# A change to a kernel

A Trainium2 kernel in raw Bass. Each change is traced through the code before it is run; then its result is given, and at the end why.

## The inputs

From the reference program:

~~~python
D_MODEL = 1024
BATCH = 1
SEQ = 256
DEPTH = 2
DEC_BATCH = 8
DEC_SEQ = 1
PAST_LEN = 2048
PAGE_SIZE = 128
N_A = DEPTH // 2
N_B = DEPTH - N_A
PLE_DIM = 256
CONV_W = 31
N_HEADS = 16
QK_NOPE = 64
QK_ROPE = 32
V_HEAD = 64
Q_LORA = 384
KV_LORA = 256
ROPE_THETA = 10000.0
SCALE = 1.0 / math.sqrt(QK_NOPE + QK_ROPE)
N_GROUPS = 4
EXPERTS_PER_GROUP = 8
N_EXPERTS = N_GROUPS * EXPERTS_PER_GROUP
TOP_K = 2
EXPERT_FF = 512
MOE_BLOCK = 128
Q_BLOCK = 128
EPS = 1e-6
kernel_name = 'yoco_conformer_mla_hmoe_step'
~~~

The reference program's inputs, by name, type and shape:

~~~text
x_prompt: float32 [1, 256, 1024]
x_sample: float32 [8, 1, 1024]
cache_conv: float32 [1, 8, 30, 1024]
cache_latent: float32 [160, 128, 256]
cache_kpe: float32 [160, 128, 32]
page_table: int32 [8, 16]
p_prompt: float32 [2, 1, 256, 256]
p_sample: float32 [2, 8, 1, 256]
g_mix: float32 [2, 1024]
g_ffn: float32 [2, 1024]
g_ple: float32 [2, 1024]
g_final: float32 [1024]
conv_w_in: float32 [1, 1024, 2048]
conv_b_in: float32 [1, 2048]
conv_w_dw: float32 [1, 31, 1024]
conv_b_dw: float32 [1, 1024]
conv_ln_g: float32 [1, 1024]
conv_ln_b: float32 [1, 1024]
conv_w_out: float32 [1, 1024, 1024]
conv_b_out: float32 [1, 1024]
g_kv_in: float32 [1024]
w_dkv: float32 [1024, 256]
g_kv_lat: float32 [256]
w_kr: float32 [1024, 32]
w_uk: float32 [256, 16, 64]
w_uv: float32 [256, 16, 64]
w_dq: float32 [1, 1024, 384]
g_q_lat: float32 [1, 384]
w_uq: float32 [1, 384, 1536]
w_o: float32 [1, 1024, 1024]
w_group: float32 [2, 1024, 4]
b_group: float32 [2, 4]
w_inner: float32 [2, 1024, 4, 8]
b_inner: float32 [2, 4, 8]
w_exp_gate: float32 [2, 32, 1024, 512]
w_exp_up: float32 [2, 32, 1024, 512]
w_exp_down: float32 [2, 32, 512, 1024]
w_ple_gate: float32 [2, 1024, 1024]
b_ple_gate: float32 [2, 1024]
w_ple_proj: float32 [2, 256, 1024]
~~~

## The kernel

This version passes the check below. Parts that the changes do not touch are left out, as marked.

~~~python
from contextlib import ExitStack
import concourse.bass as bass
from concourse import mybir
import numpy as np
F32 = mybir.dt.float32
BF16 = mybir.dt.bfloat16
I32 = mybir.dt.int32
U32 = mybir.dt.uint32
ALU = mybir.AluOpType
ACT = mybir.ActivationFunctionType
AX = mybir.AxisListType
P = 128
D = 1024
DC = D // P
SEQ = 256
NB = 8
T = SEQ + NB
TILES = [(0, P), (P, P), (SEQ, NB)]
# ... lines 19 to 21 left out
CW = 31
CTX = CW - 1
H = 16
NOPE, ROPE, VH = 64, 32, 64
QL, KL = 384, 256
QC, KC = QL // P, KL // P
# ... lines 28 to 30 left out
TOPK = 2
# ... lines 32 to 35 left out
SLOT = 32
MAX_OVER = T * TOPK // SLOT
MOST_MORE = (T - 1) // SLOT
PER = P // SLOT
# ... lines 40 to 44 left out
PLE_SLOT = 2
# ... lines 46 to 62 left out
STEPS = (CW + PER - 1) // PER
SHIFT = SEQ + PER * (STEPS - 1)
NEG = -1e30
# ... lines 66 to 73 left out
NCONST = _at
VEC = {"g_mix": 0, "g_ffn": 16, "g_ple": 32, "g_final": 48, "b_in": 56, "b_dw": 72, "ln_g": 80, "ln_b": 88,
       "b_out": 96, "g_kv_in": 104, "b_ple": 112, "g_lat": 128, "g_q": 128 + KC}
NVEC = 128 + KC + QC
def constants():
# ... lines 79 to 85 left out
    diagonal = np.where(i[None, :] <= i[:, None], 0.0, NEG)
    put("mask", slice(None), np.concatenate([diagonal, np.zeros((P, P)), diagonal], axis=1))
    pos = np.concatenate([np.arange(SEQ), np.full(NB, PAST)]).astype(np.float32)
    half = ROPE // 2
# ... lines 90 to 109 left out
class Count:
    def __init__(self, ctx, nc, name):
        self.sem = ctx.enter_context(nc.semaphore(name))
        self.base = 0
    def at(self, n):
        return self.base + n
    def ended(self, n):
        self.base += n
def setup_state(nc, ctx):
    s = Names()
    def sb(name, shape, dt=F32):
        return ctx.enter_context(nc.sbuf_tensor(name, shape, dt))
    def sem(name, layer):
        return ctx.enter_context(nc.semaphore(f"{name}{layer}"))
    s.const = sb("const", [P, NCONST])
    s.ones = sb("ones", [P, P])
    s.vec = sb("vec", [P, NVEC])
    s.hT = sb("hT", [P, DC, T])
    s.uT = sb("uT", [P, DC, T])
    s.router = sb("router", [P, 2, DC, G + E])
    s.gain = sb("gain", [P, 2, DC])
    s.rbias = sb("rbias", [P, 2, G + E])
    s.pT = sb("pT", [P, 2, PLE // P, T])
    s.rstd = sb("rstd", [P, T])
    s.eps = sb("eps", [P, 1])
    s.area = sb("area", [P, AREA])
    s.ring = s.area[:, 0:RING].rearrange("p (a n) -> p a n", a=2)
    s.w_ple = s.area[:, RING:AREA].rearrange("p (k n) -> p k n", n=D)
    s.ps = ctx.enter_context(nc.psum_tensor("ps", [P, 8, 512], F32))
    s.turned = Count(ctx, nc, "turned")
    s.turned_out_dve = Count(ctx, nc, "turned_out_dve")
    s.turned_out_act = Count(ctx, nc, "turned_out_act")
# ... lines 142 to 144 left out
    s.squares_act = Count(ctx, nc, "squares_act")
    s.squares_dve = Count(ctx, nc, "squares_dve")
    s.sums = Count(ctx, nc, "sums")
# ... lines 148 to 165 left out
    s.conv_mm = Count(ctx, nc, "conv_mm")
    s.conv_sig = Count(ctx, nc, "conv_sig")
    s.conv_z = Count(ctx, nc, "conv_z")
    s.conv_acc = Count(ctx, nc, "conv_acc")
    s.conv_diag = Count(ctx, nc, "conv_diag")
    s.conv_moved_act = Count(ctx, nc, "conv_moved_act")
    s.conv_moved_dve = Count(ctx, nc, "conv_moved_dve")
# ... lines 173 to 178 left out
    s.vec_in = Count(ctx, nc, "vec_in")
    s.gain_in = Count(ctx, nc, "gain_in")
    s.const_in = Count(ctx, nc, "const_in")
    s.ones_ready = Count(ctx, nc, "ones_ready")
# ... lines 183 to 189 stand in the diff
    s.taps_in = Count(ctx, nc, "taps_in")
    s.summed = Count(ctx, nc, "summed")
    s.router_ready = Count(ctx, nc, "router_ready")
    s.wout_in = Count(ctx, nc, "wout_in")
# ... lines 194 to 199 left out
    s.scaled = Count(ctx, nc, "scaled")
# ... lines 201 to 211 left out
    s.conv_tap = Count(ctx, nc, "conv_tap")
# ... lines 213 to 223 left out
    s.head_exp = Count(ctx, nc, "head_exp")
    s.head_p = Count(ctx, nc, "head_p")
    s.head_turned = Count(ctx, nc, "head_turned")
    s.head_pt = Count(ctx, nc, "head_pt")
# ... lines 228 to 234 stand in the diff
        ov.up, ov.acted, ov.gated = sem("ov_up", layer), sem("ov_acted", layer), sem("ov_gated", layer)
        ov.h_ready = sem("ov_h_ready", layer)
        ov.down, ov.y_ready = sem("ov_down", layer), sem("ov_y_ready", layer)
# ... lines 238 to 248 left out
def col(s, name, rows=slice(None)):
    a, n = CONST[name]
    return s.const[rows, a:a + n]
def chained(engine, count):
    made = [0]
    def link(instruction):
        made[0] += 1
        instruction.then_inc(count.sem, 1)
        engine.wait_ge(count.sem, count.at(made[0]))
    link.made = made
    return link
def turn(pe, s, g, pieces, banks=4):
    if g >= banks:
        sem = (s.turned_out_dve, s.turned_out_act)[g % 2]
        pe.wait_ge(sem.sem, (g - banks) // 2 + 1)
    for src, at in pieces:
# ... lines 265 to 267 left out
        last = pe.transpose(s.ps[0:m, 8 - banks + g % banks, at:at + n], src, col(s, "ident", slice(0, n))[:, 0:n])
    last.then_inc(s.turned.sem, 1)
def turned_copy(nc, engine, s, g, copies, banks=4, on_act=None):
    on_act = g % 2 == 1 if on_act is None else on_act
    engine.wait_ge(s.turned.sem, g + 1)
    bank = s.ps[:, 8 - banks + g % banks, :]
    for dst, src in copies:
        if not on_act:
            last = nc.vector.tensor_copy(dst, src(bank))
        else:
            last = nc.scalar.copy(dst, src(bank))
    last.then_inc((s.turned_out_dve, s.turned_out_act)[g % 2].sem, 1)
def cols_of(m, n, at=0):
    return lambda bank: bank[0:m, at:at + n]
# ... lines 282 to 293 stand in the diff
    n = Names()
    rstd = s.rstd if rstd is None else rstd
    squares_act, squares_dve, sums_at = s.squares_act.at(0), s.squares_dve.at(0), s.sums.at(1)
    rooted, inverted, normed = s.rooted.at(1), s.inverted.at(1), s.normed.at(1)
    s.squares_act.ended((chunks + 1) // 2)
    s.squares_dve.ended(chunks // 2)
    s.sums.ended(1)
    s.rooted.ended(1)
    s.inverted.ended(1)
    s.normed.ended(chunks)
    def squares_on_act():
        for c in range(0, chunks, 2):
            nc.scalar.activation(sq[:, c, :], src[:, c, :], ACT.Square).then_inc(s.squares_act.sem, 1)
    def squares_on_dve():
        for c in range(1, chunks, 2):
            nc.vector.tensor_tensor(sq[:, c, :], src[:, c, :], src[:, c, :], ALU.mult)\
                .then_inc(s.squares_dve.sem, 1)
    def sums(pe):
        for c in range(chunks):
            if c % 2 == 0:
                pe.wait_ge(s.squares_act.sem, squares_act + c // 2 + 1)
            else:
                pe.wait_ge(s.squares_dve.sem, squares_dve + c // 2 + 1)
            last = pe.matmul(s.ps[:, bank, 0:T], s.ones[:], sq[:, c, :], start=(c == 0), stop=(c == chunks - 1))
        last.then_inc(s.sums.sem, 1)
    def root_on_act(act):
        act.wait_ge(s.sums.sem, sums_at)
        root(nc, s, rstd, bank, chunks * P).then_inc(s.rooted.sem, 1)
    def apply(dve):
        dve.wait_ge(s.rooted.sem, rooted)
        nc.vector.reciprocal(rstd[:], rstd[:]).then_inc(s.inverted.sem, 1)
        dve.wait_ge(s.inverted.sem, inverted)
        for c in range(chunks):
            nc.vector.scalar_tensor_tensor(out=dst[:, c, :], in0=src[:, c, :],
                                           scalar=s.vec[:, gain + c:gain + c + 1], in1=rstd[:],
                                           op0=ALU.mult, op1=ALU.mult).then_inc(s.normed.sem, 1)
    n.squares_on_act, n.squares_on_dve, n.sums, n.root_on_act, n.apply = \
        squares_on_act, squares_on_dve, sums, root_on_act, apply
    n.inverted = inverted
    n.ready = lambda c: normed + c
    return n
def conv_stage(nc, s, io, ctxT):
    with ExitStack() as ctx:
        def sb(name, shape):
            return ctx.enter_context(nc.sbuf_tensor(name, shape, F32))
        z = sb("z", [P, DC, CTX + T])
        acc = sb("conv_acc_sb", [P, DC, T])
# ... lines 341 to 343 left out
        part = sb("sample_part", [P, DC, NB])
        tap_rows, tail, last_rows = rows[0:CW, :], rows[0:CTX, :], late[0:NB, :]
        vec_rows = odd[:, 0, :].rearrange("p (a q) -> p a q", a=2)
        moved = late[:, :].rearrange("p (q c k) -> p q c k", q=PER, c=DC)
        ring = s.ring[:, :, :].rearrange("p a n -> p (a n)")
        w_in = ring[:, 0:DC * 2 * D].rearrange("p (k n) -> p k n", k=DC)
        w_out = ring[:, DC * 2 * D:DC * 3 * D].rearrange("p (k n) -> p k n", k=DC)
        xin = s.w_ple[:, 0:3, :]
# ... lines 352 to 366 stand in the diff
        chunk = [1, 0, 3, 2, 5, 4, 7, 6]
        for c in chunk:
            first.append(([(xin[0:n, i, c * P:(c + 1) * P], t0) for i, (t0, n) in enumerate(TILES)],
                          [(s.hT[:, c, :], cols_of(P, T))]))
        first.append(([(vec_rows[:, 0, :], 0), (vec_rows[0:NVEC - P, 1, :], P)], [(s.vec[:], cols_of(P, NVEC))]))
        for half in range(2):
            first.append(([(tap_rows[:, (4 * half + c) * P:(4 * half + c + 1) * P], c * CW) for c in range(4)],
                          [(s.taps[:, 4 * half:4 * half + 4, :].rearrange("p c k -> p (c k)"),
                            cols_of(P, 4 * CW))]))
        side = []
        for c in range(DC):
            side.append(([(ctx_rows[:, i, c * P:(c + 1) * P], 120 * i) for i in range(2)],
                         [(ctxT[:, c, :], cols_of(P, NB * CTX))]))
        for i in range(2):
            for k in range(PLE // P):
                side.append(([(pin[0:n, i, j, k * P:(k + 1) * P], t0) for j, (t0, n) in enumerate(TILES)],
# ... lines 383 to 389 stand in the diff
            @block.sync
            def _(sp):
                sp.dma_start(col(s, "ident"), io["constants"][:, 0:P]).then_inc(s.ident_in.sem, 16)
                sp.dma_start(xin[:, 0:2, :], io["x_prompt"][0].rearrange("(i p) d -> p i d", p=P))\
                    .then_inc(s.setup_in.sem, 16)
                sp.dma_start(xin[0:NB, 2, :], io["x_sample"].rearrange("b s d -> (b s) d"))\
                    .then_inc(s.setup_in.sem, 16)
                for dst, src in ((vec_rows[:, 0, :], io["vectors"][0:P]),
# ... lines 398 to 404 stand in the diff
                    early.append((pin[:, i, 0:2, :], io["p_prompt"][i, 0].rearrange("(i p) d -> p i d", p=P)))
# ... lines 406 to 415 stand in the diff
                    for dst, src in (
                            (s.router[:, i, :, 0:G], io["w_group"][i].rearrange("(k p) g -> p k g", p=P)),
                            (s.router[:, i, :, G:G + E], io["w_inner"][i].rearrange("(k p) g e -> p k (g e)", p=P)),
                            (s.rbias[:, i, 0:G], io["b_group"][i:i + 1, :].broadcast_to([P, G])),
# ... lines 420 to 425 stand in the diff
                first_up(sp, s, io, 0, 0)
                first_up(sp, s, io, 0, 1)
# ... lines 428 to 443 stand in the diff
                for k in range(18):
                    pe.matmul(s.ps[:, 3, 0:P], s.ones[:], s.ones[:], start=True, stop=True)
                pe.wait_ge(s.ident_in.sem, s.ident_in.at(16))
                pe.wait_ge(s.setup_in.sem, s.setup_in.at(32))
                for k in range(DC):
                    turn(pe, s, g0 + k, first[k][0])
                pe.wait_ge(s.vec_in.sem, s.vec_in.at(32))
                turn(pe, s, g0 + DC, first[DC][0])
# ... lines 452 to 516 stand in the diff
                        .then_inc(s.conv_sig.sem, 1)
                def evict(i):
# ... lines 519 to 530 stand in the diff
                        act.wait_ge(s.turned_out_act.sem, (g0 + k + 1) // 2)
                        c = chunk[k]
                        nc.scalar.activation(squares[:, c, :], s.hT[:, c, :], ACT.Square).then_inc(s.squares_act.sem, 1)
# ... lines 534 to 540 stand in the diff
                for p, q in blocks:
# ... lines 542 to 570 stand in the diff
                G_ = nc.gpsimd
                for half in (s.turned_out_dve, s.turned_out_act):
                    pool.wait_ge(half.sem, (g1 + len(side) + (half is s.turned_out_dve)) // 2)
                ctx4 = ctxT[:].rearrange("p c (b k) -> p c b k", k=CTX)
                G_.tensor_tensor(ctx4, ctx4, s.taps[:, :, 0:CTX].rearrange("p c (a k) -> p c a k", a=1)
                                 .broadcast_to([P, DC, NB, CTX]), ALU.mult).then_inc(s.ctx_tapped.sem, 1)
# ... lines 577 to 583 left out
            def _(dve):
                link = chained(dve, s.dve)
                V = nc.vector
                def diagonal(i):
# ... lines 588 to 604 stand in the diff
                V.memset(z[:, :, 0:CTX], 0.0).then_inc(s.conv_pad.sem, 1)
                for k in range(0, len(first), 2):
                    turned_copy(nc, dve, s, g0 + k, first[k][1])
                    if k < DC:
                        dve.wait_ge(s.turned_out_dve.sem, (g0 + k) // 2 + 1)
                        c = chunk[k]
                        V.tensor_tensor(squares[:, c, :], s.hT[:, c, :], s.hT[:, c, :], ALU.mult)\
                            .then_inc(s.squares_dve.sem, 1)
# ... lines 613 to 638 stand in the diff
                        if k == 0:
                            tap = V.tensor_scalar(out, z[:, c, 0:SEQ], w, s.vec[:, b:b + 1], ALU.mult, ALU.add)
                        elif k == 1:
                            if j >= 2:
                                dve.wait_ge(s.conv_acc.sem, s.conv_acc.at((j - 1) * (CW + 1)))
                            tap = V.tensor_scalar(out, z[:, c, k:k + SEQ], w, None, ALU.mult)
                        else:
                            dve.wait_ge(s.conv_acc.sem, s.conv_acc.at(n - 1))
                            tap = V.scalar_tensor_tensor(out=out, in0=z[:, c, k:k + SEQ], scalar=w, in1=out,
                                                         op0=ALU.mult, op1=ALU.add)
                        tap.then_inc(s.conv_acc.sem, 1)
                        n += 1
# ... lines 651 to 678 stand in the diff
            ends.append(([(z[:, c, SEQ:SEQ + CTX], (c % 4) * P) for c in four],
                         [(tail[:, 512 * half:512 * half + 512], cols_of(CTX, 512))]))
            ends.append(([(z[:, c, CTX + SEQ:CTX + T], (c % 4) * P) for c in four],
                         [(last_rows[:, 512 * half:512 * half + 512], cols_of(NB, 512))]))
# ... lines 683 to 685 left out
        def stores(sp):
# ... lines 687 to 689 left out
            sp.wait_ge(s.turned_out_dve.sem, (g2 + len(ends) + 1) // 2)
            sp.wait_ge(s.turned_out_act.sem, (g2 + len(ends)) // 2)
            sp.dma_start(io["out_conv_prompt"][0, 0], tail).then_inc(s.stores.sem, 16)
            sp.dma_start(io["out_conv_sample"][0, :, CTX - 1, :], last_rows).then_inc(s.stores.sem, 16)
            sp.wait_ge(s.stores.sem, s.stores.at(48))
        def mean_and_squares(pe):
            for c in range(6, DC):
                done = pe.matmul(s.ps[:, 0, 0:T], s.ones[:], acc[:, c, :], start=False, stop=(c == DC - 1))
            done.then_inc(s.sums.sem, 1)
            for c in range(DC):
                pe.wait_ge(s.acted.sem, s.acted.at(c + 1))
                done = pe.matmul(s.ps[:, 1, 0:T], s.ones[:], sq[:, c, :], start=(c == 0), stop=(c == DC - 1))
            done.then_inc(s.sums.sem, 1)
# ... lines 703 to 706 left out
        def silu(act):
            for c in range(DC):
                act.wait_ge(s.gated.sem, s.gated.at(c + 1))
                nc.scalar.activation(sq[:, c, :], acc[:, c, :], ACT.Square).then_inc(s.acted.sem, 1)
            act.wait_ge(s.sums.sem, s.sums.at(2))
            root(nc, s, s.rstd, 1, D).then_inc(s.rooted.sem, 1)
# ... lines 713 to 719 left out
        def centre_and_norm(dve):
            link = chained(dve, s.dve)
            dve.wait_ge(s.sums.sem, s.sums.at(1))
# ... lines 723 to 746 left out
def project_residual(nc, s, layer, squares, w, xT, kc, bias=None, before=None, ready=None, on_act=None, on_dve=None,
                     on_sync=None):
    with nc.Block() as block:
# ... lines 750 to 752 left out
        def _(act):
# ... lines 754 to 756 left out
            for c in range(DC - 1):
                act.wait_ge(s.proj_out.sem, s.proj_out.at(c + 1))
                nc.scalar.activation(squares[:, c, :], s.hT[:, c, :], ACT.Square).then_inc(s.squared.sem, 1)
# ... lines 760 to 776 left out
        def _(dve):
            if on_dve is not None:
                on_dve(dve)
            for m in range(DC):
# ... lines 781 to 788 left out
                if m >= 2:
                    dve.wait_ge(s.squared.sem, s.squared.at(m))
                    if m > 2:
                        dve.wait_ge(s.summed.sem, s.summed.at(m - 2))
                    nc.vector.tensor_tensor(s.rstd[:], s.rstd[:] if m > 2 else squares[:, 0, :], squares[:, m - 1, :],
                                            ALU.add).then_inc(s.summed.sem, 1)
# ... lines 795 to 812 left out
        src = w.rearrange("l e (p k) f -> (l e) p (k f)", p=P)[bass.ds(index, 1)]
# ... lines 814 to 816 left out
    src = io["w_exp_down"].rearrange("l e (p j) d -> (l e) p (j d)", p=P)[bass.ds(index, 1)]
# ... lines 818 to 823 left out
def expert_up(pe, s, up, xT, bank, ready=None):
# ... lines 825 to 838 left out
def route_stage(nc, s, io, layer, m):
    with ExitStack() as ctx:
        def sb(name, shape, dt=F32):
            return ctx.enter_context(nc.sbuf_tensor(f"{name}{layer}", shape, dt))
# ... lines 843 to 869 left out
        room, start, end, later_at = sb("room", [P, E]), sb("start", [P, E]), sb("end", [P, E]), sb("later_at", [P, E])
# ... lines 871 to 878 left out
        g0 = s.groups
# ... lines 880 to 885 left out
        def scaled_copy(act, k):
            act.wait_ge(s.turned.sem, g0 + k + 1)
            (dst, src), = groups[k][1]
            nc.scalar.activation(dst, src(s.ps[:, 4 + (g0 + k) % 4, :]), ACT.Copy,
                                 scale=per_row[0:TILES[k // 2][1], k // 2:k // 2 + 1])\
# ... lines 891 to 964 left out
                V.tensor_copy(counting[:, 1, :], col(s, "before"))
# ... lines 966 to 1124 left out
def select(nc, s, sel, rel, at, first=0):
# ... lines 1126 to 1128 left out
        last = nc.vector.tensor_scalar(sel[:, i, :], slots, rel[:, bass.ds(at + i, 1)], None, ALU.is_equal)
    yield last
    for i in range(3):
        last = nc.vector.scalar_tensor_tensor(out=sel[:, i, :], in0=slots, scalar=rel[:, bass.ds(at + 3 + i, 1)],
                                              in1=sel[:, i, :], op0=ALU.is_equal, op1=ALU.add)
# ... lines 1134 to 1136 left out
        last = nc.vector.scalar_tensor_tensor(out=parts[0:rows, k, :], in0=m.wide[0:rows, 1, k, :], scalar=slot_of,
                                              in1=m.wide[0:rows, 0, k, :], op0=ALU.is_equal, op1=ALU.mult)
# ... lines 1139 to 1144 left out
def dispatched(pe, s, m, f, bank, at=0):
# ... lines 1146 to 1150 left out
def dispatch_copy(copy, s, layer, xT, f, bank, at=0):
    for c in (2 * f, 2 * f + 1):
        last = copy(xT[:, c, at:WIDE], s.ps[:, bank, (c % 2) * WIDE + at:(c % 2 + 1) * WIDE],
                    s.gain[:, layer, c:c + 1])
# ... lines 1155 to 1159 left out
def experts_stage(nc, s, io, layer, m):
    with ExitStack() as ctx:
        def sb(name, shape):
            return ctx.enter_context(nc.sbuf_tensor(f"{name}{layer}", shape, F32))
# ... lines 1164 to 1171 left out
        diag = y[:, 1, 0:TOPK * 3 * P].rearrange("p (k i t) -> p k i t", k=TOPK, i=3)
# ... lines 1173 to 1211 left out
        with nc.Block() as block:
# ... lines 1213 to 1357 left out
            def _(act):
# ... lines 1359 to 1363 left out
                def diagonal(source):
                    for k in range(TOPK):
                        for i, (_, rows) in enumerate(TILES):
                            last = nc.scalar.activation(diag[0:rows, k, i, 0:rows],
                                                        col(s, "ident", slice(0, rows))[:, 0:rows], ACT.Copy,
                                                        scale=source[0:rows, k, i:i + 1])
                    last.then_inc(s.diag_ready.sem, 1)
# ... lines 1371 to 1406 left out
                for c in range(DC):
                    act.wait_ge(s.added.sem, s.added.at(DC * (quads - 1) + c + 1))
                    gain = VEC["g_ple"] + DC * layer + c
# ... lines 1410 to 1522 left out
def moe(nc, s, io, layer, on_sync=None):
    with ExitStack() as ctx:
        def sb(name, shape, dt=F32):
            return ctx.enter_context(nc.sbuf_tensor(f"{name}{layer}", shape, dt))
# ... lines 1527 to 1539 left out
def ple_weights(s):
    gate = up_view(s, PLE_SLOT).rearrange("p a k f -> p (a k f)").rearrange("p (k n) -> p k n", k=DC)
# ... lines 1542 to 1546 left out
def ple_views(s):
    v = Names()
    room = s.w_ple[:, :, :].rearrange("p k n -> p (k n)")
    v.squares, v.latent_in, v.query_in = [room[:, n * DC * T:(n + 1) * DC * T].rearrange("p (c t) -> p c t", c=DC)
                                          for n in range(3)]
    return v
def ple_stage(nc, s, io, layer, m, on_sync=None):
    last = layer == 1
    sums = 2 if last else 3
    v = ple_views(s)
    w, _ = ple_weights(s)
    with ExitStack() as ctx:
        gate = ctx.enter_context(nc.sbuf_tensor(f"ple_gate{layer}", [P, 2, T], F32))
        if last:
            y = ctx.enter_context(nc.sbuf_tensor("y_rows", [P, 3, D], F32))
            per_row = ctx.enter_context(nc.sbuf_tensor("per_row", [P, 3], F32))
# ... lines 1563 to 1565 left out
        with nc.Block() as block:
# ... lines 1567 to 1613 left out
            def _(act):
                act.wait_ge(s.sums.sem, s.sums.at(1))
                root(nc, s, s.rstd, sums, D).then_inc(s.rooted.sem, 1)
                for c in range(DC):
                    act.wait_ge(s.scaled.sem, s.scaled.at(c + 1))
                    b = VEC["b_ple"] + DC * layer + c
                    nc.scalar.activation(gate[:, c % 2, :], gate[:, c % 2, :], ACT.Sigmoid,
                                         bias=s.vec[:, b:b + 1]).then_inc(s.acted.sem, 1)
                    act.wait_ge(s.proj_out.sem, s.proj_out.at(c + 1))
                    for at, dst in gains:
                        gained = nc.scalar.activation(dst[:, c, :], s.hT[:, c, :], ACT.Copy,
                                                      scale=s.vec[:, at + c:at + c + 1])
# ... lines 1626 to 1629 left out
                if last:
# ... lines 1631 to 1633 left out
                    for half in range(2):
                        out = nc.scalar.activation(y[:, 1, 512 * half:512 * half + 512], s.ps[:, 6 + half, :], ACT.Copy,
                                                   scale=per_row[:, 1:2])
# ... lines 1637 to 1691 left out
def attention_weights(s):
    w = Names()
    at = [0]
    def part(slot, k, n):
        a = at[0]
        at[0] = a + k * n
# ... lines 1698 to 1702 left out
    at[0] = 0
    w.uq = part(1, QC, H * P)
    w.uv = part(1, KC, H * VH)
    at[0] = 0
# ... lines 1707 to 1716 left out
    src = io["w_uq"][0].rearrange("(k p) (h n) -> p k h n", p=P, n=NOPE + ROPE)
# ... lines 1718 to 1721 left out
def dense(pe, s, bank, w, a, m, xT, kc, cols=slice(0, T), ready=None):
# ... lines 1723 to 1726 left out
        last = pe.matmul(s.ps[0:m, bank, 0:n], w[:, k, a:a + m], xT[:, k, cols], start=(k == 0), stop=(k == kc - 1))
# ... lines 1728 to 1774 left out
def mla_stage(nc, s, io):
    w = attention_weights(s)
    with ExitStack() as ctx:
        def sb(name, shape, stack=ctx, dt=F32):
            return stack.enter_context(nc.sbuf_tensor(name, shape, dt))
# ... lines 1780 to 1787 left out
        at = [0]
        def part(rows, *shape):
# ... lines 1790 to 1801 left out
        V = up_room(s, 0)[:, CACHE:a], up_room(s, 1)[:, CACHE:a]
        scores = up_room(s, 0)[:, UP - 3 * P:UP], up_room(s, 1)[:, a:a + 3 * P]
        rope = CONST["rope"][0]
        def roped(dst, bank, at, width=T, per_token=None):
# ... lines 1806 to 1816 left out
        early = ExitStack()
        tmp = sb("rope_parts", [P, 2, T], early)
        raw = sb("latent_raw", [P, KC, T], early)
# ... lines 1820 to 1824 left out
        def table(sp):
# ... lines 1826 to 1830 left out
        half = ROPE // 2
# ... lines 1832 to 1940 left out
        g0 = s.groups
# ... lines 1942 to 2024 left out
    for dst, src in zip(caches[b % 2], (latent_rows, kpe_rows)):
# ... lines 2026 to 2028 left out
def attention(nc, s, io, QT, KT, V, ccT, qlat, qpe, caches, idx, top, total, ob, oT, probs, sc, qpe_of):
    with ExitStack() as ctx:
        def sb(name, shape):
            return ctx.enter_context(nc.sbuf_tensor(name, shape, F32))
# ... lines 2033 to 2039 left out
        bias = sb("s_bias", [P, NB])
        g0 = s.groups
# ... lines 2042 to 2054 left out
        with nc.Block() as block:
# ... lines 2056 to 2065 left out
            def _(pe):
# ... lines 2067 to 2094 left out
                def sample_scores(b):
                    done = g0 + per * (b + 1)
# ... lines 2097 to 2209 left out
            def _(act):
# ... lines 2211 to 2216 left out
                def head_exp(h):
# ... lines 2218 to 2220 left out
                    for i, (a, n) in enumerate(tiles):
                        last = nc.scalar.activation(pr[:, h % 2, a:a + n], sc[h % 2][:, a:a + n], ACT.Exp,
                                                    bias=mx[:, h % 2, i:i + 1], accum_out=sm[:, h % 2, i:i + 1])
# ... lines 2224 to 2253 left out
def sample_outputs(nc, s, io, w, cT, kpe, c_new, qlat, qpe, ob, top, total, oT):
    with ExitStack() as ctx:
        def sb(name, shape):
            return ctx.enter_context(nc.sbuf_tensor(name, shape, F32))
# ... lines 2258 to 2311 left out
                link(V_.tensor_tensor(s_all[:], s.ps[0:NB, 1, 0:P], col(s, "own", slice(0, NB)), ALU.mult))
# ... lines 2313 to 2327 left out
                link(V_.tensor_tensor(p_own[:], col(s, "own", slice(0, NB)).rearrange("c (b h) -> c b h", h=H),
                                      p_new[:, 0:H].rearrange("c (a h) -> c a h", a=1).broadcast_to([NB, NB, H]),
                                      ALU.mult))
# ... lines 2331 to 2346 left out
def build(nc, io):
    with ExitStack() as ctx:
# ... lines 2349 to 2351 left out
        with ExitStack() as layer:
            s.taps = layer.enter_context(nc.sbuf_tensor("taps", [P, DC, CW], F32))
            ctxT = layer.enter_context(nc.sbuf_tensor("ctxT", [P, DC, NB * CTX], F32))
# ... lines 2355 to 2388 left out
~~~

## The check

Each version is built for the chip and then run in the instruction-level simulator with its race detector on. The run must end, and the outputs must be finite and agree with the reference within bounds. A version can fail by a data race, a semaphore race, a deadlock, NaN or inf, wrong values, a read of memory that it has not written, or a refusal by the build. The simulator fills memory that was never written with NaN and refuses most reads of bytes that still belong to an earlier tile.

## Change 1, to the kernel above

~~~diff
--- before.py
+++ after.py
@@ -183,7 +183,6 @@
     s.raw_act = Count(ctx, nc, "raw_act")
     s.raw_dve = Count(ctx, nc, "raw_dve")
     s.taps_moved = Count(ctx, nc, "taps_moved")
-    s.conv_diag_act = Count(ctx, nc, "conv_diag_act")
     s.conv_evicted = Count(ctx, nc, "conv_evicted")
     s.new_columns = Count(ctx, nc, "new_columns")
     s.ctx_tapped = Count(ctx, nc, "ctx_tapped")
@@ -228,7 +227,7 @@
     s.head_o = Count(ctx, nc, "head_o")
     s.head_oe = Count(ctx, nc, "head_oe")
     s.pages_in = Count(ctx, nc, "pages_in")
-    s.win_in = [Count(ctx, nc, f"win_in{i}") for i in range(4)]
+    s.win_in = [Count(ctx, nc, f"win_in{i}") for i in range(8)]
     s.over_sems = []
     for layer in range(2):
         ov = Names()
@@ -282,12 +281,9 @@
 def early_rows(s):
     p_rows = s.w_ple[:, 6:8, :].rearrange("p k n -> p (k n)")[:, 0:6 * PLE]
     return s.w_ple[0:120, 8:10, :], p_rows.rearrange("p (l i d) -> p l i d", l=2, i=3)
-def load_conv_in(sp, s, io, q):
-    w = s.ring[:, :, :].rearrange("p a n -> p (a n)")[:, 0:DC * 2 * D].rearrange("p (k n) -> p k n", k=DC)
-    src = io["conv_w_in"][0].rearrange("(k p) n -> p k n", p=P)
-    for half in range(2):
-        a = half * D + 256 * q
-        sp.dma_start(w[:, :, a:a + 256], src[:, :, a:a + 256]).then_inc(s.win_in[q].sem, 16)
+def load_conv_in(sp, s, io, k):
+    w = s.ring[:, :, :].rearrange("p a n -> p (a n)")[:, 2 * D * k:2 * D * (k + 1)]
+    sp.dma_start(w, io["conv_w_in"][0, k * P:(k + 1) * P, :]).then_inc(s.win_in[k].sem, 16)
 def root(nc, s, rstd, bank, n):
     return nc.scalar.activation(rstd[:], s.ps[:, bank, 0:T], ACT.Sqrt, bias=s.eps[:], scale=1.0 / n)
 def rms_norm(nc, s, src, dst, gain, sq, rstd=None, chunks=DC, bank=3):
@@ -352,15 +348,19 @@
         ctx_rows, pin = early_rows(s)
         room = s.w_ple[:, :, :].rearrange("p k n -> p (k n)")
         sig = room[:, 0:2 * T].rearrange("p (a t) -> p a t", a=2)
-        lin = room[:, 2 * T:3 * T]
         a, n = 3 * T, 4 * PER * STEPS * SLOT
         diag = room[:, a:a + n].rearrange("p (n q j m) -> p n q j m", n=4, q=PER, m=SLOT)
         a += n
         copies_of = room[:, a:a + 4 * PER * SHIFT].rearrange("p (n q t) -> p n q t", n=4, q=PER)
         raw = acc
         squares = z[:, :, CTX:CTX + T]
-        norm = rms_norm(nc, s, s.hT, s.uT, VEC["g_mix"], squares)
-        dve_chunks, pe_chunks = [0, 1, 2, 3], [4, 5, 6, 7]
+        norm = rms_norm(nc, s, s.hT, s.uT, VEC["g_mix"], squares, bank=6)
+        early = 3
+        def pair(m):
+            return 2 * m if m < early else 2 * ((m - early) % 2)
+        def lin(m):
+            return acc[:, DC - 1 - m, :]
+        dve_chunks, pe_chunks = [0, 3, 6], [1, 2, 4, 5, 7]
         last = len(pe_chunks) - 1
         blocks = [(p, q) for p in range(PER) for q in range(PER)]
         first = []
@@ -383,7 +383,7 @@
                              [(s.pT[:, i, k, :], cols_of(P, T))]))
         g0, g1 = s.groups, s.groups + len(first)
         s.groups += len(first) + len(side)
-        side_after = {1: range(0, 6), 2: range(6, len(side))}
+        side_after = {3: range(0, 6), 4: range(6, len(side))}
         def gain(c):
             return s.vec[:, VEC["g_mix"] + c:VEC["g_mix"] + c + 1]
         with nc.Block() as block:
@@ -398,7 +398,11 @@
                                  (vec_rows[0:NVEC - P, 1, :], io["vectors"][P:NVEC])):
                     sp.dma_start(dst, src).then_inc(s.vec_in.sem, 16)
                 sp.dma_start(tap_rows, io["conv_w_dw"][0]).then_inc(s.taps_in.sem, 16)
-                load_conv_in(sp, s, io, 0)
+                for k in range(6):
+                    load_conv_in(sp, s, io, k)
+                sp.dma_start(s.const[:, P:NCONST], io["constants"][:, P:NCONST]).then_inc(s.const_in.sem, 16)
+                for k in range(6, DC):
+                    load_conv_in(sp, s, io, k)
                 io_ctx = io["cache_conv"][0].rearrange("b k d -> (b k) d")
                 early = [(ctx_rows, io_ctx.rearrange("(i p) d -> p i d", p=120))]
                 for i in range(2):
@@ -406,10 +410,6 @@
                     early.append((pin[0:NB, i, 2, :], io["p_sample"][i].rearrange("b s d -> (b s) d")))
                 for dst, src in early:
                     sp.dma_start(dst, src).then_inc(s.early_in.sem, 16)
-                load_conv_in(sp, s, io, 1)
-                sp.dma_start(s.const[:, P:NCONST], io["constants"][:, P:NCONST]).then_inc(s.const_in.sem, 16)
-                for q in range(2, 4):
-                    load_conv_in(sp, s, io, q)
                 sp.dma_start(w_out, io["conv_w_out"][0].rearrange("(k p) n -> p k n", p=P))\
                     .then_inc(s.wout_in.sem, 16)
                 for i in range(2):
@@ -420,6 +420,10 @@
                             (s.rbias[:, i, G:G + E],
                              io["b_inner"][i:i + 1].rearrange("a g e -> a (g e)").broadcast_to([P, E]))):
                         sp.dma_start(dst, src).then_inc(s.small_in.sem, 16)
+                a = VEC["g_ffn"]
+                with nc.allow_non_contiguous_dma(reason="a small table"):
+                    sp.dma_start(s.gain[:], io["vectors"][a:a + 2 * DC].rearrange("(l r) q -> l (r q)", l=2)
+                                 .rearrange("l (p c) -> p l c", c=DC)).then_inc(s.gain_in.sem, 16)
                 sp.dma_start(io["out_conv_sample"][0, :, 0:CTX - 1, :], io["cache_conv"][0, :, 1:CTX, :])\
                     .then_inc(s.stores.sem, 16)
                 sp.wait_ge(s.conv_mm.sem, s.conv_mm.at(DC))
@@ -428,16 +432,16 @@
             @block.tensor
             def _(pe):
                 def taps_of(i):
-                    pe.wait_ge(s.conv_diag.sem, s.conv_diag.at(min(i, 1) + 1))
-                    if i >= 2:
-                        pe.wait_ge(s.conv_diag_act.sem, s.conv_diag_act.at(i - 1))
+                    pe.wait_ge(s.conv_diag.sem, s.conv_diag.at(i + 1))
                     pe.wait_ge(s.conv_moved_act.sem, s.conv_moved_act.at(i + 1))
                     if i == last:
                         pe.wait_ge(s.conv_moved_dve.sem, s.conv_moved_dve.at(1))
+                    if i >= 4:
+                        pe.wait_ge(s.conv_evicted.sem, s.conv_evicted.at(i - 3))
                     for j in range(STEPS):
                         for q in range(PER):
-                            done = pe.matmul(s.ps[SLOT * q:SLOT * (q + 1), 4 + i, 0:SEQ], diag[:, i, q, j, :],
-                                             copies_of[:, i, q, PER * j:PER * j + SEQ],
+                            done = pe.matmul(s.ps[SLOT * q:SLOT * (q + 1), 4 + i % 4, 0:SEQ], diag[:, i % 4, q, j, :],
+                                             copies_of[:, i % 4, q, PER * j:PER * j + SEQ],
                                              start=(j == 0), stop=(j == STEPS - 1))
                     done.then_inc(s.conv_tap.sem, 1)
                 pe.wait_ge(s.ones_ready.sem, s.ones_ready.at(1))
@@ -452,65 +456,75 @@
                 pe.wait_ge(s.taps_in.sem, s.taps_in.at(16))
                 for k in range(DC + 1, len(first)):
                     turn(pe, s, g0 + k, first[k][0])
-                norm.sums(pe)
-                for m in range(DC):
-                    pe.wait_ge(s.win_in[m // 2].sem, s.win_in[m // 2].at(32))
-                    if m >= 2:
+                pe.wait_ge(s.turned_out_dve.sem, (g0 + len(first) + 1) // 2)
+                pe.wait_ge(s.turned_out_act.sem, (g0 + len(first)) // 2)
+                for k in range(DC):
+                    own = (s.raw_act, s.raw_dve)[k % 2]
+                    pe.wait_ge(own.sem, own.at(k // 2 + 1))
+                    pe.wait_ge(s.win_in[k].sem, s.win_in[k].at(16))
+                    if k == 4:
+                        pe.wait_ge(s.summed.sem, s.summed.at(DC - 1))
+                        pe.matmul(s.ps[:, 6, 0:T], s.ones[:], s.rstd[:], start=True, stop=True).then_inc(s.sums.sem, 1)
+                    for m in range(early):
+                        for half in range(2):
+                            a = half * D + m * P
+                            done = pe.matmul(s.ps[:, pair(m) + half, 0:T], w_in[:, k, a:a + P], raw[:, k, :],
+                                             start=(k == 0), stop=(k == DC - 1))
+                        if k == DC - 1:
+                            done.then_inc(s.conv_mm.sem, 1)
+                for m in range(early, DC):
+                    if m < early + 2:
+                        pe.wait_ge(s.scaled.sem, s.scaled.at(2 * (m - early + 1)))
+                    else:
                         pe.wait_ge(s.conv_z.sem, s.conv_z.at(m - 1))
                     for half in range(2):
                         a = half * D + m * P
                         for k in range(DC):
-                            if m == 0 and half == 0:
-                                own = (s.raw_act, s.raw_dve)[k % 2]
-                                pe.wait_ge(own.sem, own.at(k // 2 + 1))
-                            if m == 1 and half == 0:
+                            if m == early and half == 0:
                                 pe.wait_ge(s.normed.sem, norm.ready(k))
-                            done = pe.matmul(s.ps[:, 2 * (m % 2) + half, 0:T], w_in[:, k, a:a + P],
-                                             (s.uT if m else raw)[:, k, :], start=(k == 0), stop=(k == DC - 1))
+                            done = pe.matmul(s.ps[:, pair(m) + half, 0:T], w_in[:, k, a:a + P], s.uT[:, k, :],
+                                             start=(k == 0), stop=(k == DC - 1))
                     done.then_inc(s.conv_mm.sem, 1)
-                    if m == 1:
+                    if m == early:
                         pe.wait_ge(s.early_in.sem, s.early_in.at(80))
+                        pe.wait_ge(s.scaled.sem, s.scaled.at(2 * early))
                     for k in side_after.get(m, ()):
                         turn(pe, s, g1 + k, side[k][0])
-                    if m == 6:
+                    if m == 5:
                         pe.wait_ge(s.turned_out_dve.sem, (g1 + len(side) + 1) // 2)
                         pe.wait_ge(s.turned_out_act.sem, (g1 + len(side)) // 2)
                         taps_of(0)
                 for i in range(1, last):
                     taps_of(i)
                 pe.wait_ge(s.new_columns.sem, s.new_columns.at(1))
+                pe.wait_ge(s.conv_acc.sem, s.conv_acc.at((CW + 1) * (len(dve_chunks) - 1)))
+                pe.wait_ge(s.conv_evicted.sem, s.conv_evicted.at(last))
+                for n, c in enumerate((0, 1, 2, 3, 4, 5)):
+                    pe.matmul(s.ps[:, 0, 0:T], s.ones[:], acc[:, c, :], start=(n == 0), stop=False)
+                taps_of(last)
                 pe.wait_ge(s.conv_acc.sem, s.conv_acc.at((CW + 1) * len(dve_chunks)))
-                pe.wait_ge(s.conv_evicted.sem, s.conv_evicted.at(2))
-                for c in range(6):
-                    pe.matmul(s.ps[:, 0, 0:T], s.ones[:], acc[:, c, :], start=(c == 0), stop=False)
-                taps_of(last)
             @block.scalar
             def _(act):
                 def side_copies(m):
                     for k in side_after[m]:
                         turned_copy(nc, act, s, g1 + k, side[k][1], on_act=True)
-                def diagonal(i):
-                    c = pe_chunks[i]
-                    for q in range(PER):
-                        for j in range(STEPS):
-                            done = nc.scalar.activation(diag[:, i, q, j, :], col(s, "fold"), ACT.Copy,
-                                                        scale=moved[:, q, c, PER * j:PER * j + 1])
-                    done.then_inc(s.conv_diag_act.sem, 1)
                 def move(i, some):
                     c = pe_chunks[i]
                     act.wait_ge(s.conv_z.sem, s.conv_z.at(c + 1))
+                    if i >= 4:
+                        act.wait_ge(s.conv_tap.sem, s.conv_tap.at(i - 3))
                     for p, q in some:
-                        done = nc.scalar.copy(copies_of[SLOT * p:SLOT * (p + 1), i, q, 0:SHIFT],
+                        done = nc.scalar.copy(copies_of[SLOT * p:SLOT * (p + 1), i % 4, q, 0:SHIFT],
                                               z[SLOT * q:SLOT * (q + 1), c, p:p + SHIFT])
                     return done
                 def sigmoid(m):
                     b = VEC["b_in"] + DC + m
-                    if m == 0:
-                        act.wait_ge(s.scaled.sem, s.scaled.at(1))
-                        src = sig[:, 0, :]
+                    if m < early:
+                        act.wait_ge(s.scaled.sem, s.scaled.at(2 * m + 1))
+                        src = sig[:, m % 2, :]
                     else:
                         act.wait_ge(s.conv_mm.sem, s.conv_mm.at(m + 1))
-                        src = s.ps[:, 2 * (m % 2) + 1, 0:T]
+                        src = s.ps[:, pair(m) + 1, 0:T]
                     if m >= 2:
                         act.wait_ge(s.conv_z.sem, s.conv_z.at(m - 1))
                     nc.scalar.activation(sig[:, m % 2, :], src, ACT.Sigmoid, bias=s.vec[:, b:b + 1])\
@@ -519,12 +533,8 @@
                     c = pe_chunks[i]
                     act.wait_ge(s.conv_tap.sem, s.conv_tap.at(i + 1))
                     b = VEC["b_dw"] + c
-                    nc.scalar.activation(acc[:, c, 0:SEQ], s.ps[:, 4 + i, 0:SEQ], ACT.Identity, bias=s.vec[:, b:b + 1])\
+                    nc.scalar.activation(acc[:, c, 0:SEQ], s.ps[:, 4 + i % 4, 0:SEQ], ACT.Identity, bias=s.vec[:, b:b + 1])\
                         .then_inc(s.conv_evicted.sem, 1)
-                a = VEC["g_ffn"]
-                with nc.allow_non_contiguous_dma(reason="a small table"):
-                    act.dma_start(s.gain[:], io["vectors"][a:a + 2 * DC].rearrange("(l r) q -> l (r q)", l=2)
-                                  .rearrange("l (p c) -> p l c", c=DC)).then_inc(s.gain_in.sem, 16)
                 for k in range(1, len(first), 2):
                     turned_copy(nc, act, s, g0 + k, first[k][1])
                     if k < DC:
@@ -534,7 +544,6 @@
                 act.wait_ge(s.turned_out_dve.sem, DC // 2 + 1)
                 for c in range(0, DC, 2):
                     nc.scalar.activation(raw[:, c, :], s.hT[:, c, :], ACT.Copy, scale=gain(c)).then_inc(s.raw_act.sem, 1)
-                norm.root_on_act(act)
                 act.wait_ge(s.conv_zero.sem, s.conv_zero.at(1))
                 act.wait_ge(s.turned_out_dve.sem, DC // 2 + 2)
                 act.wait_ge(s.turned_out_act.sem, DC // 2 + 1)
@@ -542,29 +551,27 @@
                     done = nc.scalar.copy(moved[SLOT * p:SLOT * (p + 1), q, :, 0:CW - p],
                                           s.taps[SLOT * q:SLOT * (q + 1), :, p:CW])
                 done.then_inc(s.taps_moved.sem, 1)
+                norm.root_on_act(act)
                 sigmoid(0)
                 sigmoid(1)
-                side_copies(1)
-                act.wait_ge(s.taps_moved.sem, s.taps_moved.at(1))
-                act.wait_ge(s.const_in.sem, s.const_in.at(16))
-                diagonal(2)
                 sigmoid(2)
-                side_copies(2)
-                diagonal(3)
+                move(0, blocks[0:8])
                 sigmoid(3)
+                side_copies(3)
+                move(0, blocks[8:]).then_inc(s.conv_moved_act.sem, 1)
                 sigmoid(4)
-                move(0, blocks[0:8])
+                side_copies(4)
+                move(1, blocks[0:12])
                 sigmoid(5)
-                move(0, blocks[8:]).then_inc(s.conv_moved_act.sem, 1)
-                move(1, blocks[0:8])
+                evict(0)
+                move(1, blocks[12:]).then_inc(s.conv_moved_act.sem, 1)
+                move(2, blocks).then_inc(s.conv_moved_act.sem, 1)
                 sigmoid(6)
-                move(1, blocks[8:]).then_inc(s.conv_moved_act.sem, 1)
-                move(2, blocks[0:12])
+                move(3, blocks).then_inc(s.conv_moved_act.sem, 1)
                 sigmoid(7)
-                move(2, blocks[12:]).then_inc(s.conv_moved_act.sem, 1)
-                move(3, blocks[0:8]).then_inc(s.conv_moved_act.sem, 1)
+                move(4, blocks[0:8]).then_inc(s.conv_moved_act.sem, 1)
                 act.wait_ge(s.gain_in.sem, s.gain_in.at(16))
-                for i in range(len(pe_chunks)):
+                for i in range(1, len(pe_chunks)):
                     evict(i)
             @block.gpsimd
             def _(pool):
@@ -588,17 +595,31 @@
                     c = pe_chunks[i]
                     for q in range(PER):
                         done = V.tensor_tensor(
-                            diag[:, i, q],
+                            diag[:, i % 4, q],
                             col(s, "fold").rearrange("p (a m) -> p a m", a=1).broadcast_to([P, STEPS, SLOT]),
                             moved[:, q, c, 0:SLOT:PER].rearrange("p (j a) -> p j a", a=1)
                             .broadcast_to([P, STEPS, SLOT]), ALU.mult)
                     done.then_inc(s.conv_diag.sem, 1)
                 def gate(m):
                     dve.wait_ge(s.conv_sig.sem, s.conv_sig.at(m + 1))
-                    src = s.ps[:, 2 * (m % 2), 0:T] if m else lin
+                    src = s.ps[:, pair(m), 0:T] if m >= early else lin(m)
                     b = VEC["b_in"] + m
                     V.scalar_tensor_tensor(out=z[:, m, CTX:CTX + T], in0=src, scalar=s.vec[:, b:b + 1],
                                            in1=sig[:, m % 2, :], op0=ALU.add, op1=ALU.mult).then_inc(s.conv_z.sem, 1)
+                def after_last_gate():
+                    c = pe_chunks[last]
+                    dve.wait_ge(s.conv_z.sem, s.conv_z.at(DC))
+                    for p, q in blocks[8:]:
+                        done = V.tensor_copy(copies_of[SLOT * p:SLOT * (p + 1), last % 4, q, 0:SHIFT],
+                                             z[SLOT * q:SLOT * (q + 1), c, p:p + SHIFT])
+                    done.then_inc(s.conv_moved_dve.sem, 1)
+                    new = acc[:, :, SEQ:T]
+                    link(V.tensor_tensor(new, z[:, :, CTX + SEQ:CTX + T],
+                                         s.taps[:, :, CTX:CW].broadcast_to([P, DC, NB]), ALU.mult))
+                    link(V.tensor_tensor(new, new, part[:], ALU.add))
+                    b = VEC["b_dw"]
+                    V.tensor_tensor(new, new, s.vec[:, b:b + DC].rearrange("p (c a) -> p c a", a=1)
+                                    .broadcast_to([P, DC, NB]), ALU.add).then_inc(s.new_columns.sem, 1)
                 V.memset(s.ones[:], 1.0).then_inc(s.ones_ready.sem, 1)
                 V.memset(s.eps[:], EPS)
                 V.memset(late[:], 0.0).then_inc(s.conv_zero.sem, 1)
@@ -613,26 +634,49 @@
                 dve.wait_ge(s.turned_out_dve.sem, DC // 2 + 1)
                 for c in range(1, DC, 2):
                     V.tensor_scalar(raw[:, c, :], s.hT[:, c, :], gain(c), None, ALU.mult).then_inc(s.raw_dve.sem, 1)
+                for c in range(1, DC):
+                    half = (s.squares_act, s.squares_dve)[c % 2]
+                    dve.wait_ge(half.sem, half.at(c // 2 + 1 - DC // 2))
+                    if c > 1:
+                        dve.wait_ge(s.summed.sem, s.summed.at(c - 1))
+                    V.tensor_tensor(s.rstd[:], s.rstd[:] if c > 1 else squares[:, 0, :], squares[:, c, :], ALU.add)\
+                        .then_inc(s.summed.sem, 1)
                 norm.apply(dve)
+                dve.wait_ge(s.taps_moved.sem, s.taps_moved.at(1))
+                dve.wait_ge(s.const_in.sem, s.const_in.at(16))
+                for i in range(3):
+                    diagonal(i)
                 dve.wait_ge(s.conv_pad.sem, s.conv_pad.at(1))
-                dve.wait_ge(s.conv_mm.sem, s.conv_mm.at(1))
-                V.tensor_tensor(sig[:, 0, :], s.ps[:, 1, 0:T], s.rstd[:], ALU.mult).then_inc(s.scaled.sem, 1)
-                V.tensor_tensor(lin, s.ps[:, 0, 0:T], s.rstd[:], ALU.mult).then_inc(s.scaled.sem, 1)
-                dve.wait_ge(s.scaled.sem, s.scaled.at(2))
+                dve.wait_ge(s.conv_mm.sem, s.conv_mm.at(early))
+                def scale(m):
+                    V.tensor_tensor(sig[:, m % 2, :], s.ps[:, pair(m) + 1, 0:T], s.rstd[:], ALU.mult)\
+                        .then_inc(s.scaled.sem, 1)
+                    V.tensor_tensor(lin(m), s.ps[:, pair(m), 0:T], s.rstd[:], ALU.mult).then_inc(s.scaled.sem, 1)
+                scale(0)
+                scale(1)
+                dve.wait_ge(s.scaled.sem, s.scaled.at(4))
                 gate(0)
-                gates_at = {(0, 14): 1, (1, 6): 2, (1, 28): 3, (2, 16): 4, (3, 2): 5, (3, 20): 6}
+                gate(1)
+                dve.wait_ge(s.conv_z.sem, s.conv_z.at(1))
+                scale(2)
+                dve.wait_ge(s.scaled.sem, s.scaled.at(6))
+                gate(2)
+                gates_at = {(0, 12): 3, (1, 2): 4, (1, 22): 5, (2, 0): 6, (2, 18): 7}
                 n = 0
                 for j, c in enumerate(dve_chunks):
                     b = VEC["b_dw"] + c
                     even = acc[:, c, 0:SEQ]
-                    if j in (1, 2):
-                        if j == 1:
-                            dve.wait_ge(s.taps_moved.sem, s.taps_moved.at(1))
-                            dve.wait_ge(s.const_in.sem, s.const_in.at(16))
-                        diagonal(j - 1)
+                    if j == 2:
+                        diagonal(3)
+                        dve.wait_ge(s.conv_tap.sem, s.conv_tap.at(1))
+                        diagonal(4)
+                        dve.wait_ge(s.ctx_tapped.sem, s.ctx_tapped.at(1))
+                        link(V.tensor_reduce(part[:], ctxT[:].rearrange("p c (b k) -> p c b k", k=CTX), AX.X, ALU.add))
                     for k in range(CW):
                         if (j, k) in gates_at:
                             gate(gates_at[j, k])
+                            if gates_at[j, k] == DC - 1:
+                                after_last_gate()
                         if k == 0:
                             dve.wait_ge(s.conv_z.sem, s.conv_z.at(c + 1))
                         w, out = s.taps[:, c, k:k + 1], (even, odd[:, j % 2, :])[k % 2]
@@ -651,28 +695,13 @@
                     dve.wait_ge(s.conv_acc.sem, s.conv_acc.at(n))
                     V.tensor_tensor(even, even, odd[:, j % 2, :], ALU.add).then_inc(s.conv_acc.sem, 1)
                     n += 1
-                dve.wait_ge(s.ctx_tapped.sem, s.ctx_tapped.at(1))
-                link(V.tensor_reduce(part[:], ctxT[:].rearrange("p c (b k) -> p c b k", k=CTX), AX.X, ALU.add))
-                gate(DC - 1)
-                c = pe_chunks[last]
-                dve.wait_ge(s.conv_z.sem, s.conv_z.at(DC))
-                for p, q in blocks[8:]:
-                    done = V.tensor_copy(copies_of[SLOT * p:SLOT * (p + 1), last, q, 0:SHIFT],
-                                         z[SLOT * q:SLOT * (q + 1), c, p:p + SHIFT])
-                done.then_inc(s.conv_moved_dve.sem, 1)
-                new = acc[:, :, SEQ:T]
-                link(V.tensor_tensor(new, z[:, :, CTX + SEQ:CTX + T],
-                                     s.taps[:, :, CTX:CW].broadcast_to([P, DC, NB]), ALU.mult))
-                link(V.tensor_tensor(new, new, part[:], ALU.add))
-                b = VEC["b_dw"]
-                V.tensor_tensor(new, new, s.vec[:, b:b + DC].rearrange("p (c a) -> p c a", a=1)
-                                .broadcast_to([P, DC, NB]), ALU.add).then_inc(s.new_columns.sem, 1)
         s.dve.ended(3)
         s.conv_acc.ended((CW + 1) * len(dve_chunks))
         s.conv_mm.ended(DC)
         s.conv_sig.ended(DC)
         s.conv_z.ended(DC)
-        s.scaled.ended(2)
+        s.scaled.ended(2 * early)
+        s.summed.ended(DC - 1)
         ends = []
         for half in range(2):
             four = range(4 * half, 4 * half + 4)
~~~

### Trace

1. The hunks in order.
- Semaphores: `conv_diag_act` goes, `win_in` grows from 4 to 8.
- `load_conv_in`: one DMA per 128 rows of the weight instead of column quarters.
- Setup: `lin(m)` becomes `acc[:, 7-m, :]`, `pair(m)` picks PSUM bank pairs, the norm uses bank 6, `dve_chunks` is [0,3,6], `pe_chunks` is [1,2,4,5,7].
- `side_after` is keyed 3 and 4.
- Sync: weight, constants and gain loads reordered; the gain load moves from scalar to sync.
- PE: `taps_of` wraps modulo 4; the first three output chunks run k-outer on `raw`; one matmul on `s.rstd` does the squares sum.
- ACT: `diagonal` goes, `move`, `sigmoid`, `evict` and the order change.
- DVE: running sum in `s.rstd`, all diagonals, `scale`, new gate places, `after_last_gate`.
- Counts: `scaled.ended(6)`, `summed.ended(7)`.

2. Names. `early = 3` stands in `conv_stage`, and the sync function assigns its own `early` list. That is a local of that function, and `pair`, `gate`, `sigmoid` and the PE code see 3. The sync function's `a` and the PE's `n` are likewise local.

3. Weights. `w_in` is ring 0:16384 as (k n) with n = 2048. The new slice `2*D*k : 2*D*(k+1)` is exactly `w_in[:, k, :]`, and rows k*128+p are the old "(k p) n". One DMA each gives 16, and PE waits `win_in[k].at(16)` for every k in the first phase, so later chunks are covered too. `early_in` still gets 5 × 16 = 80.

4. The squares sum. Does the c = 1 add read `squares[:, 0, :]` unordered? It waits only `squares_dve` ≥ 1 (`half.at(1 - 4)` on a base raised by 4 gives 1), while chunk 0's square is ACT work at k = 1. ACT's k = 3 copy follows that square and brings `turned_out_act` to 2. ACT is strict FIFO by the Trainium skill's ScalarE/VectorE queue statement, and the code already relies on a last instruction's increment to cover earlier ones. With g0 = 0 (conv comes first; the line is not printed), PE's turn 7 waits (7-4)//2+1 = 2, and DVE's k = 8 copy waits `turned` ≥ 9. So the square precedes DVE's add by that chain. For c = 2, `squares_act` ≥ 2; for c = 7, `squares_dve` ≥ 4. Each add after the first waits `summed.at(c-1)`; the total is 7, as `ended(DC - 1)` says.

5. The norm. PE at k = 4 waits `summed` ≥ 7, writes bank 6 and increments `sums` to 1. Before the loop it waits `turned_out_dve` ≥ 6 and `turned_out_act` ≥ 5, so all 11 setup copies have left banks 4 to 7. ACT's root waits `sums`, so overwriting `s.rstd` follows PE's read. DVE's reciprocal waits `rooted`, and `scale` reads `s.rstd` after `inverted`. No cycle: the moved-tap copies that now precede the root need only setup copies and `conv_zero`.

6. Early chunks. m = 0, 1, 2 use banks (0,1), (2,3), (4,5): six open groups, one bank each, so no `first_mm` clears another's bits. `conv_mm` reaches 3 at k = 7. DVE waits 3 before writing `lin` into `acc` 7, 6, 5, so every `raw` read has ended.

7. Scales and gates. `scaled` counts: 1,2 for m = 0; 3,4 for m = 1; 5,6 for m = 2. Sigmoids wait 1, 3, 5. `gate(0)` follows `scaled` ≥ 4 and `conv_sig` ≥ 1. Does scale(2) overwrite `sig[:, 0]` too soon? `dve.wait_ge(s.conv_z.sem, s.conv_z.at(1))` closes it. Sigmoid(3) writes `sig[:, 1]` after `conv_z` ≥ 2, which is gate(1).

8. Banks for later chunks. m = 3: pair 0, waits `scaled` ≥ 2 (scale(0) read banks 0,1). m = 4: pair 2, waits 4. m = 5: pair 0, waits `conv_z` ≥ 4, gate(3). m = 6: waits 5; m = 7: waits 6. Each old reader is done, sigmoid included since the gate follows it. Side transposes into banks 4 to 7 wait `scaled` ≥ 6, so scale(2) has left 4,5 and the root has left 6.

9. Side groups. g1 = 11, 12 groups. PE turn 15 needs group 11's copy, from `side_copies(3)`. ACT reaches it after sigmoid(3), needing `conv_mm` ≥ 4, incremented before the turns; `move(0, blocks[0:8])` needs gate(1) only. `side_copies(4)` follows sigmoid(4): `conv_mm` ≥ 5, `conv_z` ≥ 3. No cycle.

10. Overlays in `w_ple`, in columns: `sig` 0..528, `diag` 792..4888, `copies_of` 4888..9432 in slots of 1136. `pin` is 6144..7680, `ctx_rows` 8192..10240. Slot 0 ends at 6024, clear of `pin`, so `move(0)` may run before the side transposes. Slot 1 overlaps `pin`, but `move(1)` follows `side_copies(4)`, which waits for every side transpose. Diagonals 0 to 2 overlap `xin` (0..3072); DVE's setup copies waited those transposes.

11. Wrapped slots. i = 4 reuses diag slot 0, copies slot 0 and bank 4. DVE waits `conv_tap` ≥ 1 before `diagonal(4)`, and its later copies in `after_last_gate` follow that wait. ACT's `move(4, ...)` waits `conv_tap.at(1)`. PE waits `conv_evicted.at(1)`, `conv_diag` ≥ 5, `conv_moved_act` ≥ 5 and `conv_moved_dve` ≥ 1. ACT issues five such increments.

12. Deadlock walk. (0,12) gate 3; (1,2) gate 4, needing sigmoid(4); (1,22) gate 5, needing sigmoid(5), which needs `conv_mm` ≥ 6 with PE m = 5 waiting gate 3. ACT's `evict(0)` waits `conv_tap` 1: PE after m = 5 needs `conv_diag` 1 and `conv_moved_act` 1, both earlier. `move(2)` needs gate 4, `move(3)` gate 5, and sigmoid(6) precedes `move(3)`. DVE at j = 2 waits `conv_tap` ≥ 1 and `ctx_tapped`, both free of later DVE work. Gate 6 needs sigmoid(6). `move(4)` needs `conv_z` 8, gate 7 at (2,18), whose sigmoid(7) was issued before it. PE `taps_of(3)` needs `diagonal(3)`, made at j = 2 start. It all drains.

13. Partial sums over chunks 0 to 5. DVE chunks 0 and 3 are complete at `conv_acc` ≥ 64; chunks 1, 2, 4, 5 at `conv_evicted` ≥ 4; sample columns by `new_columns`. Bank 0 was last read by gate 7, before `new_columns`. The final wait 96 covers chunk 6. `lin` bytes in `acc` 5, 6, 7 were read by gates 2, 1, 0 before `evict`, chunk 6's taps or `new` overwrite them.

14. Links: reduce, then two in `after_last_gate`, 3 in all, matching `s.dve.ended(3)`. `part` is written before `after_last_gate` reads it. `w_in` is reloaded by sync only after `conv_mm` ≥ 8 = 3 + 5. Each new DVE operation has at most one PSUM input. SBUF does not grow; semaphores grow by three, their total not printed.

15. No fault was met. The riskiest new access is `squares[:, 0, :]` at c = 1, closed by PE's turn 7 wait on `turned_out_act` and DVE's wait on `turned`; next is the reuse of slot 0, closed by `conv_tap.at(1)`. The forecast is a pass.

Verdict before the run: it passes the check (chance of passing: 86 in 100).

### Result

The version passed the check. It also gave the right result on a Trainium2 chip.

## Why change 1 passed

A near version failed with a data race:

~~~text
RaceCondition: Single-core race (core 0)
WRITE(area) without proper synchronization with prior op READ(area) which is DVE instruction #51, but this WRITE is only synchronized with DVE instructions through #50.
[cut]
~~~

From that version to this one:

~~~diff
--- before.py
+++ after.py
@@ -657,6 +657,7 @@
                 dve.wait_ge(s.scaled.sem, s.scaled.at(4))
                 gate(0)
+                gate(1)
+                dve.wait_ge(s.conv_z.sem, s.conv_z.at(1))
                 scale(2)
-                gate(1)
                 dve.wait_ge(s.scaled.sem, s.scaled.at(6))
                 gate(2)
~~~

The most fragile place is `sig[:, 0, :]`, which `gate(0)` reads as `in1` and `scale(2)` overwrites, because `m % 2` is 0 for both. `dve.wait_ge(s.conv_z.sem, s.conv_z.at(1))` orders them: `gate(0)` makes the first `conv_z` increment.

The near version issued `scale(2)` directly after `gate(0)`, without that wait. Counting DVE instructions from 1 gives 4 memsets, 6 setup copies, 4 squares, 4 `raw` writes, 7 sums, 9 in `norm.apply` and 12 for three diagonals, 46 in all. `scale(0)` and `scale(1)` reach #50, and `gate(0)` is #51. The wait `s.scaled.at(4)` covers exactly through #50, so the message's WRITE is likely the first instruction of `scale(2)`. `sig` lies in `s.w_ple`, part of `area`, as the message says.

Rule, from the message: a DVE overwrite of bytes that an earlier DVE instruction reads needs a wait or an explicit drain that covers the earlier read. The Trainium skill's VectorE page measures only same-engine read-after-write as unsafe and does not measure this write-after-read, so harm from the near version on a chip is not run. Moving `gate(1)` ahead of `scale(2)` gives DVE work before the wait.

The trace in hindsight. The forecast was right. Step 7 decided it: it asked whether `scale(2)` overwrites `sig[:, 0]` too soon and closed that with `s.conv_z.at(1)`, the line the near version lacked. Step 15 ranked `squares[:, 0, :]` and slot 0 as riskier; the near run shows only the `sig` reuse failing. The result settles, for the check, the ordering of steps 4 and 11, the drain in step 12 and the build's acceptance of three more semaphores in step 14. Step 4 rested on g0 = 0, which is not printed, and on increments covering earlier instructions of the same queue. Step 14's reload target also stands in left-out lines.

To carry over. When a two-slot buffer is refilled on the same engine that last read the slot, check that a wait or an explicit drain that covers that read, not only a wait on an earlier producer's count, stands before the refill.
